# A change to a kernel

A Trainium2 kernel in raw Bass. Each change is traced through the code before it is run; then its result is given, and at the end why.

## The inputs

From the reference program:

~~~python
D_MODEL = 1024
BATCH = 1
SEQ = 256
DEPTH = 2
N_A = DEPTH // 2
N_B = DEPTH - N_A
HEAD_DIM = 64
MIX_WIDTH = D_MODEL
MEM_HEADS = 4
MEM_WIDTH = MEM_HEADS * HEAD_DIM
MEM_LEN = 256
CONV_CH = MIX_WIDTH - MEM_WIDTH
CONV_K = 3
NSA_HEADS = CONV_CH // HEAD_DIM
NSA_KV_GROUPS = 2
NSA_HPG = NSA_HEADS // NSA_KV_GROUPS
N_BRANCH = 3
NSA_Q_WIDTH = NSA_HEADS * HEAD_DIM
NSA_GATE_WIDTH = NSA_HEADS * N_BRANCH
CMP_LEN = 32
CMP_STRIDE = 16
CMP_HIDDEN = 256
SEL_BLOCK = 64
SEL_TOPK = 16
N_LOCAL_SEL = 2
WINDOW = 512
Q_BLOCK = 128
REL_BUCKETS = 32
REL_MAX_DIST = 1024
FF_DIM = 4 * D_MODEL
EPS = 1e-6
NEG = -1e30
FORCE_SCORE = 1e4
DEPTH_2 = 1
CHUNK = 64
NORM_EPS = 1e-6
RWKV_HEAD = 64
RWKV_WIDTH = D_MODEL
RWKV_HEADS = RWKV_WIDTH // RWKV_HEAD
DECAY_LORA = 64
AAA_LORA = 64
GATE_LORA = 128
RWKV_GN_EPS = 64e-5
RWKV_SPLITS = (RWKV_WIDTH, 2 * RWKV_WIDTH, 3 * RWKV_WIDTH, 3 * RWKV_WIDTH + DECAY_LORA, 3 * RWKV_WIDTH + DECAY_LORA + AAA_LORA)
SSD_WIDTH = 2 * D_MODEL
def setup_inputs(seed=0):
    out = dict(first_inputs(seed))
    for name, value in second_inputs(seed + 1).items():
        if name != "x":
            out[name + "_2"] = value
    return out
def setup_inputs(seed=0):
    import zlib
    import numpy as np
    out = dict(_drawn_inputs(seed))
    spreads = {}
    factors = {'b_q_gain': 5.214,
     'k_gain': 3.906,
     'mem_norm': 4.303,
     'mem_q_gain': 8.0,
     'mem_k_gain': 4.683,
     'b_gate_2': 3.558,
     'rwkv_w_decay_2': 4.713,
     'rwkv_k_k_2': 8.729,
     'rwkv_ln_g_2': 5.847,
     'rwkv_ln_b_2': 8.0,
     'ssd_norm_g_2': 3.428,
     'b_router_group_2': 38.469,
     'b_router_expert_2': 42.945,
     'cmp_pos': 2.811,
     'rwkv_r_k_2': 4.353,
     'ffn_norm_g_2': 4.361}
    for name, (base, spread) in spreads.items():
        noise = np.random.default_rng([zlib.crc32(name.encode()), seed]).standard_normal(out[name].shape)
        drawn = base * np.exp(spread * noise) if base else spread * noise
        out[name] = jnp.asarray(drawn.astype(out[name].dtype))
    for name, factor in factors.items():
        out[name] = (out[name] * factor).astype(out[name].dtype)
    return out
~~~

## The kernel

This version passes the check below. Parts that the changes do not touch are left out, as marked.

~~~python
from contextlib import ExitStack, contextmanager
import numpy as np
import concourse.bass as bass
from concourse import mybir
F32 = mybir.dt.float32
F32R = mybir.dt.float32r
BF16 = mybir.dt.bfloat16
I32 = mybir.dt.int32
ALU = mybir.AluOpType
ACT = mybir.ActivationFunctionType
AX = mybir.AxisListType
P = 128
S = 256
NT = S // P
D = 1024
KD = D // P
# ... lines 17 to 29 left out
NC = S // CMP_S - 1
# ... lines 31 to 33 left out
RC = RW // P
LORA = 64
CT = 64
CH = S // CT
R_COLS = 3 * RW + 2 * LORA + P
SW = 2048
SH = SW // HD
SG = 4
# ... lines 42 to 45 left out
NE, NG, EPG, DE = 32, 4, 8, 512
RING = 4
SLOTS = 64
FAR = 1024.0
UC = 512
# ... lines 51 to 57 left out
    parts = {}
# ... lines 59 to 88 left out
class Chain:
    def __init__(self, eng, sem):
        self.eng, self.sem, self.n = eng, sem, 0
# ... lines 92 to 95 left out
def three(pe, dst, left, right, start, stop):
    inside = not (start or stop)
# ... lines 98 to 103 stand in the diff
        self.turned, self.led, self.left = turned, led, left
    def tensor(self, pe, x_ready=None):
        if x_ready is not None:
            pe.wait_ge(x_ready, NT)
        for c in range(KD // 2):
            for t in range(NT):
                mm = pe.transpose(self.bank(c)[:, t * P:(t + 1) * P], self.x(t, c), self.ident)
            mm.then_inc(self.turned, 1)
    def scalar(self, act):
        for c in range(KD // 2):
            act.wait_ge(self.turned, c + 1)
            act.activation(self.part[:, c, 0:S], self.bank(c), ACT.Copy, scale=self.gain(c)).then_inc(self.led, 1)
    def vector(self, dve):
        for c in range(KD // 2):
            dve.wait_ge(self.led, c + 1)
            dve.scalar_tensor_tensor(self.part[:, c, S:], self.bank(c), self.gain(c),
                                     self.part[:, c, 0:S].bitcast(F32), ALU.mult, ALU.subtract).then_inc(self.left, 1)
class Stream:
    def __init__(self, slots, sems):
        self.slots, self.sems = slots, sems
        self.src = []
        self.need = {}
        self.done = {}
        self.issued = 0
    def count(self):
        loads = [0] * RING
        for n, src in enumerate(self.src):
# ... lines 131 to 133 left out
    def view(self, n):
        _, kc, cols = self.src[n]
        return self.slots[:, n % RING, 0:kc * cols].rearrange("p (k c) -> p k c", k=kc)
# ... lines 137 to 140 left out
        src, kc, cols = self.src[n]
        before = [u for u in range(n - RING, -1, -RING) if self.src[u] is not None][:1]
        assert not before or before[0] < end
        if before and before[0] in self.done:
            sp.wait_ge(*self.done[before[0]])
        dst = self.view(n) if len(src.shape) == 3 else self.slots[:, n % RING, 0:kc * cols]
        sp.dma_start(dst, src).then_inc(self.sems[n % RING], 16)
    def prefetch(self, sp, end, ahead=0):
# ... lines 149 to 152 left out
def program(nc, a, out, at, dumps=()):
    with ExitStack() as ctx:
        seen = {}
        def sb(name, shape, dt=F32, on=None, side=None):
            seen[name] = seen.get(name, 0) + 1
            name = name if seen[name] == 1 else f"{name}_{seen[name]}"
            return (on or ctx).enter_context(nc.sbuf_tensor(name, shape, dt, side=side) if side
                                              else nc.sbuf_tensor(name, shape, dt))
        used, cooling = [], []
        def sem(name):
            used.append(nc.alloc_semaphore(name=f"{name}_{len(seen)}_{len(used)}"))
            return used[-1]
# ... lines 165 to 173 left out
        def meeting():
            with nc.Block() as block:
                yield block
            end_stage()
        ps = ctx.enter_context(nc.psum_tensor("ps", [P, 8, 512], F32))
# ... lines 179 to 182 left out
        hT = sb("hT", [P, KD, S])
        sb("right_edge", [P, 24], side="right")
        def c_(name):
            lo, hi = at[name]
            return const[:, lo:hi]
        ident = c_("ident")
# ... lines 189 to 194 left out
                    def _(sp):
                        sp.dma_start(dd, t[tuple(slice(None) for _ in t.shape)]).then_inc(ds, 16)
                        sp.wait_ge(ds, 16)
        stream = Stream(slots, [ctx.enter_context(nc.semaphore(f"weights_landed_{s}")) for s in range(RING)])
        unit = {}
# ... lines 200 to 207 left out
        def columns(w, c0, c1, rows=D):
# ... lines 209 to 246 left out
        def keep_warm(pe, n, bank=7):
            nought = c_("noughts").bitcast(BF16)
            for _ in range(n):
                pe.matmul(ps[:, bank], nought[:, 0:P], nought[:, 0:UC], start=True, stop=True)
        def stage(name, n_jobs, produce, consume, on_vector=lambda j: j % 2 == 0, uses=(), loads=(), ahead=0):
# ... lines 252 to 257 left out
            with meeting() as block:
# ... lines 259 to 268 left out
                def _(dve):
                    chain = Chain(dve, chain_v)
                    for j in range(n_jobs):
                        if on_vector(j):
                            dve.wait_ge(full, j + 1)
                            consume(dve, j, bank(j), chain, True).then_inc(free_v, 1)
                @block.scalar
                def _(act):
                    chain = Chain(act, chain_a)
                    for j in range(n_jobs):
                        if not on_vector(j):
                            act.wait_ge(full, j + 1)
                            consume(act, j, bank(j), chain, False).then_inc(free_a, 1)
                @block.sync
                def _(sp):
                    for dst, src in loads:
                        sp.dma_start(dst, src).then_inc(loaded, 16)
                    if uses:
                        stream.prefetch(sp, max(dict(uses)) + 1, ahead)
# ... lines 288 to 294 stand in the diff
            followed, next_hi = sem(name + "_followed"), sem(name + "_next_hi")
            half_chunks = KD // 2
# ... lines 297 to 303 left out
            for _, _, products in units:
# ... lines 305 to 310 left out
                whole[1].append((full, n_full) if done else (used, n_used))
            with ExitStack() as on:
                own = pair is None
# ... lines 314 to 336 stand in the diff
                    for n in range(len(units)):
# ... lines 338 to 355 stand in the diff
                        def _(pool):
# ... lines 357 to 370 stand in the diff
                                    if half == 0 and first and job >= n_banks:
                                        b = job - n_banks
                                        pe.wait_ge(free_v if on_vector(b) else free_a, nth(b))
                                    for k in range(step.start, step.stop):
                                        c = first_chunk + half * half_chunks + k
# ... lines 376 to 396 left out
                    def _(act):
                        chain = Chain(act, chain_a)
                        def split_w(n, s):
# ... lines 400 to 404 left out
                            act.activation(w[0][:, s, :], raw[:, s, :], ACT.Copy).then_inc(w_hi, 1)
                        def split_h(g, s):
                            c = slice(groups[g] + s.start, groups[g] + s.stop)
                            act.activation(pair[0][:, c, :], src[:, c, :], ACT.Copy).then_inc(h_hi, 1)
                        def empty(j):
# ... lines 410 to 412 left out
                            if act_then:
# ... lines 414 to 430 stand in the diff
                        def split_h(g, s):
                            dve.wait_ge(h_hi, after(g, s))
                            c = slice(groups[g] + s.start, groups[g] + s.stop)
                            dve.tensor_tensor(pair[1][:, c, :], src[:, c, :], pair[0][:, c, :].bitcast(F32),
                                              ALU.subtract).then_inc(h_lo, 1)
# ... lines 436 to 439 left out
                        def later(j):
# ... lines 441 to 458 stand in the diff
        def feature_products(u0, n_chunks):
            products = [(j, "feature", (j % 4) * P, P, None, True, True) for j in range(n_chunks)]
            return [(u0 + j // 4, 0, products[j:j + 4]) for j in range(0, n_chunks, 4)]
        def token_products(u0, n_units, width=UC):
# ... lines 463 to 466 left out
        def feature_chunk(pe, u, c0, width, dst, src=None):
# ... lines 468 to 471 left out
        def token_tile(pe, u, c0, width, t, dst, src=None, first=True, last=True):
# ... lines 473 to 487 left out
        cols = sb("cols", [P, 3, P])
# ... lines 489 to 510 left out
        for name, _, n in gain_rows:
# ... lines 512 to 518 left out
        first = ctx.enter_context(ExitStack())
# ... lines 520 to 527 left out
        def opening(mem, rows, table, hb, kn, kv, sq, st):
# ... lines 529 to 545 left out
            with meeting() as block:
# ... lines 547 to 683 left out
                def _(pe):
# ... lines 685 to 727 left out
                    for pair in range(MW // P):
                        pe.wait_ge((xT_v, xT_a)[pair], 1)
                        for t in range(NT):
# ... lines 731 to 744 stand in the diff
                    @block.scalar
# ... lines 746 to 751 stand in the diff
                            if in_parts or c % 2:
                                act.wait_ge(turned, c + 1)
                            for gname, g0, (hi, lo) in in_parts:
                                act.activation(hi[:, c, :], ps[:, c, 0:S], ACT.Copy, scale=col(gname, g0 + c))\
                                    .then_inc(led, 1)
# ... lines 757 to 760 left out
                    def _(dve):
# ... lines 762 to 764 left out
                        for h in range(2):
# ... lines 766 to 771 stand in the diff
                                for gname, g0, dst in plain:
                                    dve.tensor_scalar(dst[:, c, :], ps[:, c, 0:S], col(gname, g0 + c), None, ALU.mult)
                            for n, (gname, g0, (hi, lo)) in enumerate(in_parts):
                                dve.wait_ge(led, c * len(in_parts) + n + 1)
# ... lines 776 to 788 left out
                    def _(pool):
                        pool.wait_ge(squares, NT)
                        pool.tensor_scalar(stat[:, 0, :], stat[:, 0, :], EPS, None, ALU.add).then_inc(squares, 1)
                        pool.wait_ge(squares, NT + 1)
                        pool.tensor_tensor(stat[:, 1, :], stat[:, 0, :], c_("minus_half")[:, 0:NT], ALU.pow)\
                            .then_inc(rooted, 1)
                    @block.sync
                    def _(sp):
                        if sync:
                            sync(sp)
# ... lines 799 to 802 left out
                def _(pe):
                    keep_warm(pe, warm)
                @block.scalar
                def _(act):
                    for dst, src, sq, st, g, k in items:
                        act.activation(sq, src, ACT.Square, scale=HD ** -0.5 / k).then_inc(sums, 1)
                    for n, (dst, src, sq, st, g, k) in enumerate(items):
                        act.wait_ge(means, 2 * n + 2)
                        act.activation(st[:, 1], st[:, 0], ACT.Sqrt).then_inc(roots, 1)
# ... lines 812 to 834 left out
        def attention(name, items, cat, cT=None):
# ... lines 836 to 846 left out
            with ExitStack() as on:
# ... lines 848 to 867 left out
                with meeting() as block:
# ... lines 869 to 990 left out
                    def _(act):
# ... lines 992 to 1019 left out
                        def empty(i):
                            it = items[i]
                            for o, c0, c1 in it["empty"]:
                                act.wait_ge(given, given_after[i + 1])
# ... lines 1024 to 1026 left out
                        for i in range(n + 2):
                            if i < n:
                                exps(i)
                            if 1 <= i <= n:
# ... lines 1031 to 1054 stand in the diff
                    mm = pe.transpose(bank[:, t * P:(t + 1) * P], src[:, t, j * P:(j + 1) * P], ident)
                return mm
# ... lines 1057 to 1063 left out
        def turn_into_pair(name, src, chunks, pair, scale=None):
            turned, led, left = sem(name + "_turned"), sem(name + "_hi"), sem(name + "_lo")
# ... lines 1066 to 1075 left out
                def _(act):
                    for c in range(chunks):
                        act.wait_ge(turned, c + 1)
                        act.activation(pair[0][:, c, :], ps[:, c % 8, 0:S], ACT.Copy, scale=scale(c) if scale else 1.0)\
                            .then_inc(led, 1)
                @block.vector
                def _(dve):
                    for c in range(chunks):
                        dve.wait_ge(led, c + 1)
                        dve.scalar_tensor_tensor(pair[1][:, c, :], ps[:, c % 8, 0:S], scale(c) if scale else 1.0,
                                                 pair[0][:, c, :].bitcast(F32), ALU.mult, ALU.subtract)\
                            .then_inc(left, 1)
# ... lines 1088 to 1262 left out
        def conv_layer(kn, first):
            with ExitStack() as on:
# ... lines 1265 to 1318 left out
                def turn(pe, j, bank):
                    of, pair = divmod(j, MW // P)
                    for t in range(NT):
                        src = (qn[:, t], kn[:, 1, t])[of]
                        mm = pe.transpose(bank[:, t * P:(t + 1) * P], src[:, pair * P:(pair + 1) * P], ident)
                    return mm
                stage("mem_turns", 2 * MW // P, turn, lambda eng, j, bank, chain, vector:
                      copy(eng, vector, (qT[:, j] if j < 2 else mem_kT[:, 1, j - 2]), bank[:, 0:S]))
                inner.close()
# ... lines 1328 to 1334 stand in the diff
                sq = sb("mq_sq", [P, NT, MW], on=on)
# ... lines 1336 to 1393 left out
                    def _(pe):
                        keep_warm(pe, 10)
# ... lines 1396 to 1417 left out
                def turn(pe, j, bank):
                    for k in range(2):
                        mm = pe.transpose(bank[:, k * P:k * P + G * NC], hidden[:, j, k * P:(k + 1) * P],
                                          ident[0:G * NC, 0:G * NC])
                    return mm
# ... lines 1423 to 1602 left out
        def nsa_layer(sh, first, keys, held):
            with ExitStack() as on:
# ... lines 1605 to 1628 left out
                for t in range(NT):
# ... lines 1630 to 1632 left out
                    for k0 in range(0, NH // 2, pairs):
# ... lines 1634 to 1648 left out
                        items.append(dict(
# ... lines 1650 to 1656 left out
                            empty=[(0, 0, 4)] * (done == 4) + [(1, 0, 4)] * (done == NH // 2)))
                attention("nsa", items, cat, cT)
# ... lines 1659 to 1666 stand in the diff
                r = sb("rw_r", [P, RC, S], on=on)
# ... lines 1668 to 1670 left out
                with ExitStack() as on2:
                    shifted = sb("rw_shifted", [P, 2, S + 1], on=on2)
                    raw = lambda j: (r, k, v, lora)[j // RC][:, j % RC, :]
                    def consume(eng, j, bank, chain, vector):
# ... lines 1675 to 1678 left out
                        chain(eng.tensor_tensor(raw(j), bank[:, 0:S], sh[:, 1:], ALU.subtract))
                        return eng.tensor_tensor(raw(j), raw(j), sh[:, 0:S], ALU.add)
# ... lines 1681 to 1687 stand in the diff
                    bh = sb("rw_b", [P, RC, S], on=on2)
                    kh = sb("rw_k", [P, RC, S], on=on2)
# ... lines 1690 to 1695 left out
                    with ExitStack() as on3:
                        rwkv_chunks(on3, flat(v), flat(r), flat(k), gate, bonus, qr, bh, kh, flat(kk), carry)
# ... lines 1698 to 1727 stand in the diff
            tmp = sb("rw_tmp", [P, RC, S], on=on)
            sums = sb("rw_sums", [P, RC * CH, CT], on=on)
# ... lines 1730 to 1990 left out
                def _(pe):
                    for n, (g, p, s) in enumerate(order):
                        if s >= 0:
                            pe.wait_ge(taken, n - 1)
                            products(pe, g, p, s).then_inc(made, 1)
# ... lines 1996 to 2132 left out
        def ssd(keep):
            HG = SH // SG
            GW = SW // SG
            with ExitStack() as on:
# ... lines 2137 to 2140 left out
                with ExitStack() as on2:
# ... lines 2142 to 2161 left out
                    with meeting() as block:
                        @block.tensor
                        def _(pe):
# ... lines 2165 to 2195 left out
                            for i, src in enumerate((z_, u_)):
                                for t in range(NT):
                                    lo = (i * NT + t) * SH
# ... lines 2199 to 2205 stand in the diff
                                if n < 2:
                                    act.wait_ge(stream.sems[u0 % RING], stream.need[u0])
                                else:
                                    act.wait_ge(stream.sems[(u0 + n // 2) % RING], stream.need[u0 + n // 2])
                                    act.wait_ge(full, 2 * (n - 1))
                                raw, w = piece(n)
                                act.activation(w[0][:, s, :], raw[:, s, :], ACT.Copy).then_inc(w_hi, 1)
# ... lines 2213 to 2250 left out
                        def _(dve):
                            dve.wait_ge(dt_full, 1)
                            dve.tensor_scalar(z_, ps[0:SH, 7, 0:S], ssd_cols[:, 0:1], None, ALU.add).then_inc(dt_in, 1)
                            def split_w(n, s):
                                dve.wait_ge(w_hi, n + 2 if s.stop == KD else 1)
                                raw, w = piece(n)
                                dve.tensor_tensor(w[1][:, s, :], raw[:, s, :], w[0][:, s, :].bitcast(F32), ALU.subtract)\
                                    .then_inc(w_lo, 1)
# ... lines 2259 to 2265 left out
                            def other_taps(j):
                                dve.wait_ge(raw_out, j + 1)
                                d = part(j)
                                for tap in (2, 1, 0):
                                    back = 3 - tap
                                    last = dve.scalar_tensor_tensor(d[:, back:], raws[:, j % n_raw, 0:S - back],
# ... lines 2272 to 2339 left out
                with meeting() as block:
# ... lines 2341 to 2351 left out
                    def _(pe):
# ... lines 2353 to 2393 left out
                                    turn_y(g - 2, hg - 1)
# ... lines 2395 to 2400 stand in the diff
                            act.wait_ge(z_made, NT * g + t + 1)
# ... lines 2402 to 2440 left out
                    def _(pool):
                        for g in range(SG):
                            pool.wait_ge(means, g + 1)
                            pool.tensor_tensor(st[:, 1, g], st[:, 0, g], c_("minus_half")[:, 0:NT], ALU.pow)\
                                .then_inc(roots, 1)
                    @block.vector
                    def _(dve):
# ... lines 2448 to 2470 left out
                        def inputs(g):
                            if g >= 2:
                                dve.wait_ge(given, (g - 1) * HG)
                            for t in range(NT):
                                last = dve.tensor_tensor(per_head(xdt[:, g % 2, t, :]),
# ... lines 2476 to 2497 left out
                        def take_lo(g, half):
                            dve.wait_ge(y_hi, 2 * g + half + 1)
                            for c in range(2):
                                j = n_gc * g + 2 * half + c
                                last = dve.scalar_tensor_tensor(y_pair[1][:, j, :], y_bank(g, half)[:, c * S:(c + 1) * S],
# ... lines 2503 to 2528 left out
                        take_lo(SG - 2, 1)
                        scale(SG - 1)
# ... lines 2531 to 2546 stand in the diff
                    branch, half = divmod(j // NT, 2)
# ... lines 2548 to 2550 left out
                    if branch:
                        dve.tensor_tensor(part(by_a), part(by_a), src, ALU.add)
                split_stage("gate", token_products(ug, 4), lambda eng, j, bank, chain, vector:
# ... lines 2554 to 2564 stand in the diff
            landed = sem("router_landed")
            def load(sp):
                for lo, w in ((0, a["w_router_group_2"][0]), (NG, a["w_router_expert_2"][0])):
                    n = w.shape[1]
                    sp.dma_start(wr[:, :, lo:lo + n], w.rearrange("(k p) c -> p k c", p=P)).then_inc(landed, 16)
# ... lines 2570 to 2572 left out
        def router(flag, scaled, h_tok, rank, wr, gate_parts, eye, rows, stored):
            with ExitStack() as on:
# ... lines 2575 to 2598 left out
                with meeting() as block:
# ... lines 2600 to 2638 left out
                    def _(dve):
# ... lines 2640 to 2717 left out
                        dve.tensor_copy(rows[:, :], ps[0:NE, 3, 0:S]).then_inc(taken, 1)
                        dve.wait_ge(turned, 2)
                        dve.tensor_copy(flag[:, :], ps[0:1, 0, S:S + 1])
                    @block.sync
# ... lines 2722 to 2728 stand in the diff
            def load(sp):
                for s in range(MORE):
                    src, kc, _ = stream.src[unit["moe"] + RING + s]
# ... lines 2732 to 2770 left out
                def view(n):
                    return slot(n).rearrange("p (k c) -> p k c", k=4 if n % 3 == 2 else KD)
# ... lines 2773 to 3105 left out
        ahead = ctx.enter_context(ExitStack())
# ... lines 3107 to 3127 left out
        ahead.close()
# ... lines 3129 to 3136 stand in the diff
                    by_b = sb("by_b", [P, NT, D], on=on2)
                    bias = sb("gate_bias", [P, 2 * D], on=on2)
# ... lines 3139 to 3173 left out
         "w_exp_up_2 w_exp_down_2 final_norm_g_2").split()
# ... lines 3175 to 3181 stand in the diff
    for n in ("w_exp_gate_2", "w_exp_up_2", "w_exp_down_2"):
        w = arrays["in_" + n][0]
        rows, cols = w.shape[1:]
# ... lines 3185 to 3192 left out
~~~

## The check

Each version is built for the chip and then run in the instruction-level simulator with its race detector on. The run must end, and the outputs must be finite and agree with the reference within bounds. A version can fail by a data race, a semaphore race, a deadlock, NaN or inf, wrong values, a read of memory that it has not written, or a refusal by the build. The simulator fills memory that was never written with NaN and refuses most reads of bytes that still belong to an earlier tile.

## Change 1, to the kernel above

~~~diff
--- before.py
+++ after.py
@@ -98,6 +98,39 @@
     pe.matmul(dst, left[0], right[0], start=start, stop=False, skip_group_check=inside)
     pe.matmul(dst, left[0], right[1], start=False, stop=False, skip_group_check=inside)
     return pe.matmul(dst, left[1], right[0], start=False, stop=stop, skip_group_check=inside)
+class Ahead:
+    def __init__(self, stream, u, ring, pieces, in_ring=True):
+        self.stream, self.u, self.ring, self.pieces, self.in_ring = stream, u, ring, pieces, in_ring
+    def raw(self, j):
+        half = self.stream.src[self.u][1] // 2
+        return self.stream.view(self.u)[:, j * half:(j + 1) * half, :]
+    def part(self, p, j):
+        _, kc, cols = self.stream.src[self.u]
+        return self.ring[p][:, j, 0:kc // 2 * cols].rearrange("p (k c) -> p k c", c=cols)
+    def scalar(self, act, led):
+        act.wait_ge(self.stream.sems[self.u % RING], self.stream.need[self.u])
+        for j in range(self.pieces):
+            act.activation(self.part(0, j), self.raw(j), ACT.Copy).then_inc(led, 1)
+    def vector(self, dve, led):
+        for j in range(self.pieces):
+            dve.wait_ge(led, j + 1)
+            dve.tensor_tensor(self.part(1, j), self.raw(j), self.part(0, j).bitcast(F32), ALU.subtract)
+class TurnedIn:
+    def __init__(self, count, produce, bank, part, rounds, need, turned, led, left):
+        self.count, self.produce, self.bank, self.part = count, produce, bank, part
+        self.rounds, self.need, self.turned, self.led, self.left = rounds, need, turned, led, left
+    def tensor(self, pe):
+        for g in range(self.count):
+            self.produce(pe, g).then_inc(self.turned, 1)
+    def scalar(self, act, r):
+        for g in range(*self.rounds[r]):
+            act.wait_ge(self.turned, g + 1)
+            act.activation(self.part(0, g), self.bank(g), ACT.Copy).then_inc(self.led, 1)
+    def vector(self, dve, r):
+        for g in range(*self.rounds[r]):
+            dve.wait_ge(self.led, g + 1)
+            dve.tensor_tensor(self.part(1, g), self.bank(g), self.part(0, g).bitcast(F32), ALU.subtract)\
+                .then_inc(self.left, 1)
 class Turning:
     def __init__(self, x, bank, ident, part, gain, turned, led, left):
         self.x, self.bank, self.ident, self.part, self.gain = x, bank, ident, part, gain
@@ -288,7 +321,8 @@
                     if loads:
                         sp.wait_ge(loaded, 16 * len(loads))
         def split_stage(name, units, consume, src, pair=None, depth=3, on_vector=lambda j: j % 2 == 0, loads=(),
-                        act_then=None, dve_then=None, on_pool=None, early=None, ahead=0, warm_after=0, turning=None):
+                        act_then=None, dve_then=None, on_pool=None, early=None, ahead=0, warm_after=0, turning=None, given=None,
+                        turned_in=None):
             full, used, free_v, free_a = (sem(f"{name}_{s}") for s in ("full", "used", "free_v", "free_a"))
             w_hi, w_lo, h_hi, h_lo = (sem(f"{name}_{s}") for s in ("w_hi", "w_lo", "h_hi", "h_lo"))
             chain_v, chain_a, loaded = sem(name + "_chain_v"), sem(name + "_chain_a"), sem(name + "_loaded")
@@ -314,23 +348,33 @@
                 if own:
                     pair = [sb(f"{name}_h_{part}", [P, len(groups) * half_chunks, S], F32R, on=on)
                             for part in ("hi", "lo")]
-                w_split = [sb(f"{name}_w_{part}", [P, depth, half_chunks * UC], F32R, on=on) for part in ("hi", "lo")]
+                w_split = given.ring if given and given.in_ring else \
+                    [sb(f"{name}_w_{part}", [P, depth, half_chunks * UC], F32R, on=on) for part in ("hi", "lo")]
+                n_given = given.pieces if given else 0
+                assert not given or given.u == units[0][0]
                 def piece(n):
                     u = units[n // 2][0]
                     raw = stream.view(u)[:, (n % 2) * half_chunks:(n % 2 + 1) * half_chunks, :]
                     cols = stream.src[u][2]
+                    if n < n_given and not given.in_ring:
+                        return raw, [given.part(p, n) for p in range(2)]
                     return raw, [p[:, n % depth, 0:half_chunks * cols].rearrange("p (k c) -> p k c", c=cols)
                                  for p in w_split]
                 def steps(n):
                     return [slice(0, 1), slice(1, 2), slice(2, half_chunks)] if n == 0 else [slice(0, half_chunks)]
                 def after(n, s):
                     return n + 3 if s.stop == half_chunks else s.stop
-                def programme(split_w, split_h, empty, later=None, split_next=None, turn=None):
+                def w_after(n, s):
+                    return n + 1 - n_given if n_given else after(n, s)
+                def programme(split_w, split_h, empty, later=None, split_next=None, turn=None, turn_in=None):
                     for n in range(min(depth, n_pieces)):
-                        for s in steps(n):
+                        for i, s in enumerate(steps(n)):
                             if own and n < len(groups):
                                 split_h(n, s)
-                            split_w(n, s)
+                            if n >= n_given:
+                                split_w(n, s)
+                            if turn_in and n == 0:
+                                turn_in(i)
                     if own:
                         for g in range(depth, len(groups)):
                             split_h(g, slice(0, half_chunks))
@@ -338,18 +382,18 @@
                         for p in (2 * n + depth, 2 * n + 1 + depth):
                             if p < n_pieces:
                                 split_w(p, slice(0, half_chunks))
-                        if early and n == len(units) - 1:
+                        at_end = n == len(units) - 1
+                        if later and n:
+                            for j in whole[0][n - 1]:
+                                later(j)
+                        if early and at_end:
                             split_next()
-                        if turn and n == len(units) - 1:
+                        if turn and at_end:
                             turn()
                         for j in whole[0][n]:
                             empty(j)
-                        if later:
-                            for j in whole[0][n - 1] if n else ():
+                            if later and at_end:
                                 later(j)
-                    if later:
-                        for j in whole[0][-1]:
-                            later(j)
                 with meeting() as block:
                     if on_pool:
                         @block.gpsimd
@@ -357,14 +401,19 @@
                             on_pool(pool, free_v, nth)
                     @block.tensor
                     def _(pe):
-                        keep_warm(pe, 8)
+                        keep_warm(pe, 2 if turned_in else 8 if not given else 5 if own else 2)
+                        if turned_in:
+                            turned_in.tensor(pe)
                         for n, (u, first_chunk, products) in enumerate(units):
                             for half in range(2):
                                 _, w = piece(2 * n + half)
                                 for step, (job, kind, c0, width, t, first, last) in \
                                         [(s, p) for s in steps(2 * n + half) for p in products]:
                                     if job == products[0][0]:
-                                        pe.wait_ge(w_lo, after(2 * n + half, step))
+                                        if 2 * n + half >= n_given:
+                                            pe.wait_ge(w_lo, w_after(2 * n + half, step))
+                                    if turned_in and 2 * n + half < 2 and turned_in.need(2 * n + half, step, t):
+                                        pe.wait_ge(turned_in.left, turned_in.need(2 * n + half, step, t))
                                         if own:
                                             g = groups.index(first_chunk + half * half_chunks)
                                             pe.wait_ge(h_lo, after(g, step))
@@ -414,17 +463,15 @@
                                 act.wait_ge(free_v, nth(j))
                                 act_then(act, j).then_inc(followed, 1)
                         def split_next():
-                            w, raw, u = early
-                            act.wait_ge(stream.sems[u % RING], stream.need[u])
-                            for j in range(2):
-                                act.activation(w[0][:, j], raw(j), ACT.Copy).then_inc(next_hi, 1)
+                            early.scalar(act, next_hi)
                         programme(split_w, split_h, empty, split_next=split_next,
-                                  turn=turning and (lambda: turning.scalar(act)))
+                                  turn=turning and (lambda: turning.scalar(act)),
+                                  turn_in=turned_in and (lambda r: turned_in.scalar(act, r)))
                     @block.vector
                     def _(dve):
                         chain = Chain(dve, chain_v)
                         def split_w(n, s):
-                            dve.wait_ge(w_hi, after(n, s))
+                            dve.wait_ge(w_hi, w_after(n, s))
                             raw, w = piece(n)
                             dve.tensor_tensor(w[1][:, s, :], raw[:, s, :], w[0][:, s, :].bitcast(F32), ALU.subtract)\
                                 .then_inc(w_lo, 1)
@@ -441,18 +488,16 @@
                             dve.wait_ge(followed, j + 1)
                             dve_then(dve, j, chain)
                         def split_next():
-                            w, raw, u = early
-                            for j in range(2):
-                                dve.wait_ge(next_hi, j + 1)
-                                dve.tensor_tensor(w[1][:, j], raw(j), w[0][:, j].bitcast(F32), ALU.subtract)
+                            early.vector(dve, next_hi)
                         programme(split_w, split_h, empty, later if dve_then else None, split_next,
-                                  turning and (lambda: turning.vector(dve)))
+                                  turning and (lambda: turning.vector(dve)),
+                                  turned_in and (lambda r: turned_in.vector(dve, r)))
                     @block.sync
                     def _(sp):
                         for dst, source in loads:
                             sp.dma_start(dst, source).then_inc(loaded, 16)
                         for n, (u, _, _) in enumerate(units):
-                            stream.done[u] = (w_lo, 2 * (n + 1) + 2)
+                            stream.done[u] = (w_lo, 2 * (n + 1) + (2 if not n_given else -n_given))
                         stream.prefetch(sp, units[-1][0] + 1, ahead)
                         if loads:
                             sp.wait_ge(loaded, 16 * len(loads))
@@ -731,14 +776,14 @@
                             mm = pe.transpose(ps[:, 4 + pair, t * P:(t + 1) * P], kn[:, 0, t, pair * P:(pair + 1) * P],
                                               ident)
                         mm.then_inc(k_turned, 1)
-        def norm(name, src, outs, scaled=None, sync=None):
+        def norm(name, src, outs, scaled=None, sync=None, early=None):
             with ExitStack() as on:
                 if scaled is None:
                     scaled = sb(name + "_scaled", [P, NT, D], on=on)
                 stat = sb(name + "_stat", [P, 2, NT], on=on)
                 squares, rooted, scaled_v, scaled_a = \
                     (sem(name + s) for s in ("_squares", "_rooted", "_scaled_v", "_scaled_a"))
-                turned, led = sem(name + "_turned"), sem(name + "_led")
+                turned, led, next_hi = (sem(name + s) for s in ("_turned", "_led", "_next_hi"))
                 in_parts = [o for o in outs if isinstance(o[2], list)]
                 plain = [o for o in outs if not isinstance(o[2], list)]
                 with meeting() as block:
@@ -746,6 +791,8 @@
                     def _(act):
                         act.activation(scaled[:, 0, :], src[:, 0, :], ACT.Square, scale=D ** -0.5,
                                        accum_out=stat[:, 0, 0:1]).then_inc(squares, 1)
+                        if early:
+                            early.scalar(act, next_hi)
                         act.wait_ge(rooted, 1)
                         act.activation(scaled[:, 1, :], src[:, 1, :], ACT.Copy, scale=stat[:, 1, 1:2]).then_inc(scaled_a, 1)
                         for c in range(KD):
@@ -766,6 +813,8 @@
                             half = slice(h * UC, (h + 1) * UC)
                             dve.tensor_scalar(scaled[:, 0, half], src[:, 0, half], stat[:, 1, 0:1], None, ALU.mult)\
                                 .then_inc(scaled_v, 1)
+                        if early:
+                            early.vector(dve, next_hi)
                         for c in range(KD):
                             if c % 2 == 0:
                                 dve.wait_ge(turned, c + 1)
@@ -1031,24 +1080,28 @@
                                 take(i - 1)
                             if i >= 2:
                                 empty(i - 2)
+        def ahead_of(name, u, on, depth, side=None, in_ring=True):
+            return Ahead(stream, u, [sb(f"{name}_w{'' if in_ring else '0'}_{s}", [P, depth, KD // 2 * UC], F32R, on=on,
+                                        side=side) for s in ("hi", "lo")], 1, in_ring)
         def mlp_first(layer, on):
             u = unit[f"mlp{layer}"]
-            w = [sb(f"mlp{layer}_w0_" + s, [P, 2, KD // 2, UC], F32R, on=on, side="right") for s in ("hi", "lo")]
+            w = [sb(f"mlp{layer}_w0_" + s, [P, 2, KD // 2 * UC], F32R, on=on, side="right") for s in ("hi", "lo")]
             h_near = sb(f"mlp{layer}_h_near", [P, KD // 2, 2 * S], F32R, on=on, side="right")
-            return (w, lambda j: stream.view(u)[:, j * KD // 2:(j + 1) * KD // 2, :], u), h_near
+            return Ahead(stream, u, w, 2), h_near
         def half_turning(name, layer, half, part, bank):
             turned, led, left = (sem(f"{name}_{s}") for s in ("turned", "led", "left"))
             c0 = half * KD // 2
             return Turning(lambda t, c: x[:, t, (c0 + c) * P:(c0 + c + 1) * P], bank, ident, part,
                            lambda c: col("mlp_norm", layer * KD + c0 + c), turned, led, left)
-        def add_projection(name, u0, src, early=None, layer=None, h_near=None):
+        def add_projection(name, u0, src, early=None, layer=None, h_near=None, given=None, pair=None,
+                           turned_in=None):
             def consume(eng, j, bank, chain, vector):
                 half, t = divmod(j, NT)
                 dst = x[:, t, half * UC:(half + 1) * UC]
                 return eng.tensor_tensor(dst, dst, bank, ALU.add)
             turning = h_near is not None and half_turning(name, layer, 0, h_near, lambda c: ps[:, 4 + c, 0:S])
             split_stage(name, token_products(u0, 2), consume, src, on_vector=lambda j: True, depth=2, early=early,
-                        turning=turning)
+                        turning=turning, given=given, pair=pair, turned_in=turned_in)
         def turn_into(name, src, chunks, dst, dst0=0, scale=None):
             def produce(pe, j, bank):
                 for t in range(NT):
@@ -1328,7 +1381,7 @@
                 attention("mem_attn0", [memory_item(0, t, qT, nconv, [(1, 2, 4)]) for t in range(NT)], cat)
                 early, h_near = mlp_first(0, first)
                 add_projection("out0", unit["out0"], cat, early, 0, h_near)
-                return early[0], h_near
+                return [w[:, :, :].rearrange("p j (k c) -> p j k c", c=UC) for w in early.ring], h_near
         def memory_queries(layer, q, qT):
             with ExitStack() as on:
                 qn = sb("mq_n", [P, NT, MW], on=on)
@@ -1659,8 +1712,8 @@
                 inner.close()
                 early, h_near = mlp_first(1, first)
                 add_projection("out1", unit["out1"], cat, early, 1, h_near)
-                return early[0], h_near
-        def rwkv(by_a):
+                return [w[:, :, :].rearrange("p j (k c) -> p j k c", c=UC) for w in early.ring], h_near
+        def rwkv(by_a, first, held):
             with ExitStack() as on:
                 lora = sb("rw_lora", [P, 2, S], on=on)
                 v = sb("rw_v", [P, RC, S], on=on)
@@ -1681,7 +1734,8 @@
                     n_ch = R_COLS // P
                     split_stage("rwkv_in", feature_products(u0, n_ch), consume, hT, on_vector=lambda j: True,
                                 loads=[(w_da[0:LORA, :], a["rwkv_w_decay_2"][0]), (w_da[LORA:P, :], a["rwkv_w_a_2"][0]),
-                                       (w_g, a["rwkv_w_g_2"][0])])
+                                       (w_g, a["rwkv_w_g_2"][0])], given=first)
+                held.close()
                 flat = lambda z: z[:, :, :].rearrange("p c s -> p (c s)")
                 with ExitStack() as on2:
                     qr = sb("rw_qr", [P, RC * CH, 2 * CT], on=on2)
@@ -1698,30 +1752,19 @@
                 pair = [sb("yaT_" + part, [P, RC, S], F32R, on=on) for part in ("hi", "lo")]
                 rows = lambda t: slice(t * HD, (t + 1) * HD)
                 y_of = flat(k).rearrange("p (n c f) -> p n c f", n=CH, c=RC)
-                turned, led = sem("ya_turned"), sem("ya_led")
-                with meeting() as block:
-                    @block.tensor
-                    def _(pe):
-                        for n in range(CH):
-                            for c in range(RC):
-                                for hp in range(2):
-                                    mm = pe.matmul(ps[rows(hp), n, c * CT:(c + 1) * CT], y_of[rows(hp), n, c, :],
-                                                   c_("ident64")[rows(hp), :], start=True, stop=True)
-                            mm.then_inc(turned, 1)
-                    @block.scalar
-                    def _(act):
-                        for n in range(CH):
-                            act.wait_ge(turned, n + 1)
-                            act.activation(pair[0][:, :, n * CT:(n + 1) * CT],
-                                           ps[:, n].rearrange("p (c s) -> p c s", c=RC), ACT.Copy).then_inc(led, 1)
-                    @block.vector
-                    def _(dve):
-                        for n in range(CH):
-                            dve.wait_ge(led, n + 1)
-                            part = slice(n * CT, (n + 1) * CT)
-                            dve.tensor_tensor(pair[1][:, :, part], ps[:, n].rearrange("p (c s) -> p c s", c=RC),
-                                              pair[0][:, :, part].bitcast(F32), ALU.subtract)
-                project("up_rwkv", unit["up_rwkv"], None, by_a, pair=pair)
+                turned, led, left = (sem("ya_" + s) for s in ("turned", "led", "left"))
+                def turn(pe, n):
+                    for c in range(RC):
+                        for hp in range(2):
+                            mm = pe.matmul(ps[rows(hp), n, c * CT:(c + 1) * CT], y_of[rows(hp), n, c, :],
+                                           c_("ident64")[rows(hp), :], start=True, stop=True)
+                    return mm
+                turned_in = TurnedIn(CH, turn, lambda n: ps[:, n].rearrange("p (c s) -> p c s", c=RC),
+                                     lambda p, n: pair[p][:, :, n * CT:(n + 1) * CT],
+                                     [(0, 2), (2, CH), (CH, CH)],
+                                     lambda piece, step, t: CH // NT * (t + 1) if piece == 0 else None,
+                                     turned, led, left)
+                project("up_rwkv", unit["up_rwkv"], None, by_a, pair=pair, turned_in=turned_in)
         def rwkv_prepare(on, lora, r, k, v, w_da, w_g, qr, bh, kh, kk, carry, bonus, gate):
             dec = sb("rw_dec", [P, RC, S], on=on)
             aa = sb("rw_a", [P, RC, S], on=on)
@@ -2199,7 +2242,7 @@
                                     mm = pe.transpose(ps[:, 6, lo:lo + SH], src[:, t * P:(t + 1) * P], ident[0:SH, 0:SH])
                             mm.then_inc(dt_turned, 1)
                             pe.wait_ge(xs_out, nx // 2)
-                            keep_warm(pe, 24)
+                            keep_warm(pe, 9)
                         @block.scalar
                         def _(act):
                             def split_w(n, s):
@@ -2395,6 +2438,8 @@
                         for g in (SG - 2, SG - 1):
                             for half in range(2):
                                 turn_y(g, half)
+                                if g == SG - 1:
+                                    keep_warm(pe, 7)
                     @block.scalar
                     def _(act):
                         def open_z(g, t):
@@ -2531,16 +2576,18 @@
                         for half in range(2):
                             take_lo(SG - 1, half)
             return y_pair
-        def project(name, u0, src, dst, parts=1, pair=None, depth=3, loads=()):
+        def project(name, u0, src, dst, parts=1, pair=None, depth=3, loads=(), given=None, turned_in=None):
             units = [(u0 + half * parts + r, r * KD, [(half * NT + t, "token", 0, UC, t, r == 0, r == parts - 1)
                                                       for t in range(NT)])
                      for half in range(2) for r in range(parts)]
             split_stage(name, units, lambda eng, j, bank, chain, vector:
                         copy(eng, vector, dst[:, j % NT, (j // NT) * UC:(j // NT + 1) * UC], bank),
-                        src, pair=pair, depth=depth, loads=loads)
+                        src, pair=pair, depth=depth, loads=loads, given=given,
+                        turned_in=turned_in)
         def merge(by_a, by_b, bias, gates):
             with ExitStack() as on:
                 ug = unit["gate"]
+                out_first = ahead_of("out2", unit["out2"], on, 1, in_ring=False)
                 cols_of = lambda j: slice((j // NT) * UC, (j // NT + 1) * UC)
                 gate_of = lambda j: gates[:, j % NT, cols_of(j)]
                 def weigh(dve, j, chain):
@@ -2554,11 +2601,18 @@
                             eng.tensor_tensor(gate_of(j), bank, bias[:, cols_of(j)], ALU.add),
                             hT, on_vector=lambda j: True,
                             act_then=lambda act, j: act.activation(gate_of(j), gate_of(j), ACT.Sigmoid),
-                            dve_then=weigh, warm_after=26)
-            with ExitStack() as on:
-                mT = sb("mergedT", [P, KD, S], on=on)
-                turn_into("merge_turn", by_a, KD, mT)
-                add_projection("out2", unit["out2"], mT)
+                            dve_then=weigh, early=out_first, warm_after=14, depth=2)
+                pair = [sb("mergedT_" + s, [P, KD, S], F32R, on=on) for s in ("hi", "lo")]
+                turned, led, left = (sem("merge_" + s) for s in ("turned", "led", "left"))
+                def turn(pe, c):
+                    for t in range(NT):
+                        mm = pe.transpose(ps[:, c, t * P:(t + 1) * P], by_a[:, t, c * P:(c + 1) * P], ident)
+                    return mm
+                turned_in = TurnedIn(KD, turn, lambda c: ps[:, c, 0:S], lambda p, c: pair[p][:, c, :],
+                                     [(0, 2), (2, 4), (4, KD)],
+                                     lambda piece, step, t: max(2, step.stop) if piece == 0 else KD,
+                                     turned, led, left)
+                add_projection("out2", unit["out2"], None, given=out_first, pair=pair, turned_in=turned_in)
         NR = NG + NE
         def router_inputs(on):
             wr = sb("w_router", [P, KD, NR], on=on)
@@ -2722,7 +2776,7 @@
                     def _(sp):
                         sp.wait_ge(taken, 1)
                         sp.dma_start(gate_row, rows[:, :]).then_inc(stored, 16)
-        MORE = 5
+        MORE = 6
         def more_slots(on):
             more = sb("moe_slots", [P, MORE, KD * UC], on=on)
             landed_more = [on.enter_context(nc.semaphore(f"moe_landed_{s}")) for s in range(MORE)]
@@ -3129,8 +3183,10 @@
         first.close()
         with ExitStack() as on:
             by_a = sb("by_a", [P, NT, D], on=on)
-            norm("n4", x, [("attn_norm", 0, hT)])
-            rwkv(by_a)
+            with ExitStack() as on2:
+                rwkv_first = ahead_of("rwkv_in", unit["rwkv"], on2, 3, side="right")
+                norm("n4", x, [("attn_norm", 0, hT)], early=rwkv_first)
+                rwkv(by_a, rwkv_first, on2)
             with ExitStack() as on2:
                 with ExitStack() as on3:
                     yb_pair = ssd(on3)
@@ -3175,7 +3231,7 @@
 def kernel(**inputs):
     import concourse.bacc as bacc
     from concourse.bass_utils import run_bass_kernel_spmd
-    nc = bacc.Bacc("TRN2", target_bir_lowering=False, num_devices=1)
+    nc = bacc.Bacc("TRN2", target_bir_lowering=False, num_devices=1, dynamic_dma_scratch_size=2048)
     const, at = constants()
     arrays = {f"in_{n}": np.ascontiguousarray(inputs[n]) for n in NAMES}
     arrays["in_const"] = const
~~~

### Trace

**Step 1. The diff in order.**
- `Ahead` is new: ACT and DVE split the first `pieces` halves of a unit into `ring`, with one increment of `led` per piece.
- `TurnedIn` is new: PE turns into a bank, ACT writes hi, DVE writes lo. Its semaphores are `turned`, `led`, `left`.
- `split_stage` gains `given` and `turned_in`. It changes the `w_split` buffers, `piece`, `w_after`, `programme`, the warm-up count, the PE waits on `w_lo` and `h_lo`, and `stream.done`.
- `norm` gains `early` and a `next_hi` semaphore.
- `ahead_of` is new; `mlp_first` returns an `Ahead` with a flat ring. `add_projection` and `project` pass the new arguments on.
- `rwkv` takes `first` and `held`, passes `given=first` and closes `held`. The `ya` turning block moves into `up_rwkv` (banks 0..3).
- The `keep_warm` counts in `ssd` change (24 to 9, and a new 7).
- `merge` uses `out_first`, gate depth 2, and a pair turned through banks 0..7.
- `MORE` goes from 5 to 6, and `dynamic_dma_scratch_size=2048` is set.

**Step 2. Do the weight semaphore counts fit with `given`?** For `rwkv_in`, `n_given` = 1. `programme` skips `split_w(0, s)`. Pieces 1, 2 and onwards have one step each, so after piece n `w_lo` stands at n. `w_after(n, s)` returns `n + 1 - 1` = n. Piece 1 waits for 1, piece 5 for 5. `stream.done[u]` is `2 * (n + 1) - 1`: for unit 0 it is 1, when piece 1 is split; for unit 3 it is 7, piece 7. Piece 0 was split in `norm`, before that stage's meeting ended. With `given` None, `w_after` falls back to `after`, and the constant is still +2. The counts agree.

**Step 3. PE waits on the hidden-side pair.** The lines after the change nest thus:

`if job == products[0][0]:` / `if 2 * n + half >= n_given:` / `pe.wait_ge(w_lo, ...)`

`if turned_in and 2 * n + half < 2 and turned_in.need(...):` / `pe.wait_ge(turned_in.left, ...)` / `if own:` / `pe.wait_ge(h_lo, after(g, step))`

The unchanged `if own:` lines sit at the same indent as `pe.wait_ge(turned_in.left, ...)`. They used to belong to `if job == products[0][0]:` and now belong to the `turned_in` condition. Both users of `turned_in`, `up_rwkv` and `out2`, pass `pair=pair`, so `own` is False there. In every stage with `own` True, `turned_in` is None. The wait on `h_lo` is therefore never issued by any stage.

**Step 4. Does something else order the pair for own stages without `given`?** `programme` on DVE runs `split_h(n, s)` and then `split_w(n, s)`. For piece 0, step 0, the `w_lo` increment 1 comes from the instruction after the DVE write of `pair[1]` chunk 0, and that write waited on `h_hi`, so ACT's `pair[0]` is covered too. PE waits on `w_lo` ≥ 1, 2, 3 for the three steps and 4 for piece 1. Groups at or past `depth` are split before any piece at or past `depth`. The Trainium skill calls the Vector queue strict FIFO, so `w_lo` stands in for `h_lo` here. These stages probably still hold.

**Step 5. The same question for `rwkv_in`.** It is called with `given=first` and no `pair`, so `own` is True and `n_given` = 1. At n = 0, half = 0 the test `0 >= 1` is false, so no wait on `w_lo`. `turned_in` is None, so no wait on `left` and none on `h_lo`. PE runs `keep_warm(pe, 5)` and then the products of piece 0: steps `slice(0,1)`, `slice(1,2)`, `slice(2,4)`, together reading `rwkv_in_h_hi` and `rwkv_in_h_lo` chunks 0..3.

Who writes these bytes? In the same block, ACT runs `act.activation(pair[0][:, c, :], src[:, c, :], ACT.Copy).then_inc(h_hi, 1)`, and DVE runs `dve.tensor_tensor(pair[1][:, c, :], ...).then_inc(h_lo, 1)`. The pair is allocated in this stage (`if own: pair = [sb(...)]`), so no earlier meeting covers the writes. Bank-release waits apply only to `job >= n_banks`, and they are about PSUM. The first PE wait on DVE work in this stage is at piece 1. Piece 0's twelve or more matmuls per step are ordered after nothing ACT or DVE did here.

**Step 6. Would the read be of unwritten memory instead?** The five warm-up matmuls of 512 columns take about 427 ns each on a cold array and 216 ns warm, so 1.1 to 2.1 µs. ACT's first copy of 256 columns takes about 0.4 µs, and DVE's subtraction follows in about 0.4 µs. Chunk 0 is likely to be written when PE arrives, and chunks 2..3 soon after, while PE works through steps 0 and 1 (3 products × 4 chunks of output each). On that timing the values may even be right. The accesses are unordered all the same, which a race detector reports; NaN or an unwritten read needs PE to arrive first.

**Step 7. `TurnedIn` in `up_rwkv`.** CH = 4, rounds (0,2), (2,4), (4,4). Piece 0 needs `left` ≥ 2 for t = 0 and ≥ 4 for t = 1, which matches token columns 0..127 and 128..255. Piece 1 returns None, but the piece 0 products already waited for 4. If jobs 0 and 1 write banks 0 and 1, those were drained at `left` 2; the bank lines are left out.

**Step 8. `TurnedIn` in `out2`.** Eight turns use banks 0..7, rounds (0,2), (2,4), (4,8). Piece 0 needs 2, 2, 4 by step, piece 1 needs 8. Chunks read by each step are `step.stop` or fewer, so the waits cover them. Piece 0's weights come from the gate stage, whose meeting has ended.

**Step 9. `programme` order with `later` in the gate stage.** DVE's `later(j)` for unit n−1 waits on `followed` from ACT's `empty(j)` in iteration n−1, which precedes ACT's iteration n. In the last unit ACT runs `early.scalar`, then `empty`; DVE's `early.vector` waits on `next_hi` 1 only. There is no cycle in the printed lines. The load of `out2` ahead of time depends on `prefetch`, which is left out.

**Step 10. Memory.** The totals for `MORE = 6` and the ahead rings cannot be formed from the printed lines.

**Step 11. Weighing.** The fault met first is the unordered read by PE of the `rwkv_in` pair in piece 0, since `if own:` was captured by the `turned_in` condition and `given` removes the `w_lo` wait that would have stood in. It is present on every schedule. An unwritten read is only possible if PE gets there sooner than estimated. The forecast is a data race in `rwkv_in`.

Verdict before the run: it fails with a data race (chance of passing: 4 in 100).

### Result

The version failed with a data race.

~~~text
RaceCondition: Single-core race (core 0)
READ(rwkv_in_h_hi) without proper synchronization with prior op WRITE(rwkv_in_h_hi) which is Activation instruction #354, but this READ is only synchronized with Activation instructions through #353.
Prior Instruction I-5499 : ACT Activation out=[dt.float32r@rwkv_in_h_hi_set:[[2048, 128], [1, 256]]] in=[dt.float32@hT_set:[[2048, 128], [1, 256]], 0, 1, 0] func=ActivationFunctionType.Copy  update:S[rwkv_in_h_hi_108_6]++1
Current Instruction I-4842 :  PE Matmult out=[dt.float32@ps_set:[[4096, 128], [1, 256]]] in=[dt.float32r@rwkv_in_h_hi_set:[[2048, 128], [1, 256]], dt.float32r@rwkv_in_w_hi_set:[[6144, 128], [1, 128]]] start_tensor_calc=True stop_tensor_calc=False tile_size=(128, 128) tile_position=(0, 0) 
~~~

## Trying a fix

Step 5 found it: PE I-4842 reads `rwkv_in_h_hi` ordered only through Activation #353, while #354, I-5499, writes it and bumps `h_hi`. The repair returns `if own:` to the `products[0][0]` test, outside the `n_given` test; that also restores `h_lo` waits in other own stages.

~~~diff
--- before.py
+++ after.py
@@ -413,9 +413,9 @@
                                         if 2 * n + half >= n_given:
                                             pe.wait_ge(w_lo, w_after(2 * n + half, step))
-                                    if turned_in and 2 * n + half < 2 and turned_in.need(2 * n + half, step, t):
-                                        pe.wait_ge(turned_in.left, turned_in.need(2 * n + half, step, t))
                                         if own:
                                             g = groups.index(first_chunk + half * half_chunks)
                                             pe.wait_ge(h_lo, after(g, step))
+                                    if turned_in and 2 * n + half < 2 and turned_in.need(2 * n + half, step, t):
+                                        pe.wait_ge(turned_in.left, turned_in.need(2 * n + half, step, t))
                                     if half == 0 and first and job >= n_banks:
                                         b = job - n_banks
~~~

DVE raises `h_lo` to 1, 2, 3 in group 0 and 4 in group 1, exactly the values `after` asks for, and each increment follows a wait on `h_hi`, so both halves are covered. No cycle arises, since `split_h` waits for no matmul. The remaining risk is a fault hidden behind this one: the new `keep_warm(pe, 7)` on bank 7 in `ssd`, or the buffers of `MORE = 6`. A pass is more likely than not. Chance of passing: 85 in 100.

The patched version passed the check.

The run confirms the forecast: the race is gone and neither named risk, the warm-up on bank 7 or `MORE = 6`, fails the check; the patched version was not run on a chip. The patch cures the fault. It keeps every part of the change, and the overlap it removes is the unordered read itself. Whether other own stages pass without the restored wait was not tested alone. The printed lines show no second place to mend.

## Why change 1 failed

The rule comes from the message and from the Trainium skill's architecture page: the engines run in parallel, and only semaphores order them. Before the change two waits protected these lines, `h_lo` for own stages and `w_lo`, whose increment follows `split_h` on DVE.

DVE waits on `h_hi` before incrementing `h_lo`, so one wait covers both halves. A chip is exposed too, since five warm-up matmuls are only a delay; whether PE would arrive first is not run.

The trace in hindsight. The forecast was right, and by the right cause. Step 3 saw that `if own:` had been captured; step 5 decided it by adding that `given` removes the piece 0 `w_lo` wait.

The patched version settles, for the check, the doubts of steps 7, 9 and 10, since it keeps those lines. Step 4's "probably" fits the report naming `rwkv_in`; the patch restores the wait in those stages as well. Steps 7, 9 and 10 leaned on left-out lines and said so.

To carry over. When a new condition is inserted above an indented block in an issue loop, check which `if` now owns each wait below it, then find the caller for which both the captured wait and its usual stand-in are skipped, here `own` with `given` and no `turned_in`.
